# A change to a kernel

A Trainium2 kernel in Tile. Each change is traced through the code before it is run; then its result is given, and at the end why.

## The inputs

From the reference program:

~~~python
D_MODEL = 1024
BATCH = 1
SEQ = 256
DEPTH = 1
D_RNN = 1024
RNN_HEADS = 16
RNN_HEAD_DIM = D_RNN // RNN_HEADS
CONV_WIDTH = 4
LRU_C = 8.0
D_SG = 1024
SG_GROUPS = 8
SG_GROUP_DIM = D_SG // SG_GROUPS
SG_CHUNK = 128
N_EXPERTS = 32
TOP_K = 4
D_EXPERT = 1024
SWIGLU_LIMIT = 7.0
SWIGLU_ALPHA = 1.702
MOE_BLOCK = 256
EPS = 1e-6
N_MOD = 6
IN_SPLITS = (D_RNN, 2 * D_RNN, 2 * D_RNN + D_SG, 2 * D_RNN + 2 * D_SG, 2 * D_RNN + 2 * D_SG + D_MODEL)
D_IN = 2 * D_RNN + 2 * D_SG + 2 * D_MODEL
kernel_name = "hybrid_rglru_gmlp_moe_adaln"
_first_inputs = setup_inputs
_narrow_inputs = setup_inputs
~~~

The reference program's inputs, by name, type and shape:

~~~text
x: float32 [1, 256, 1024]
c: float32 [1, 1024]
ada_w: float32 [1, 1024, 6144]
ada_b: float32 [1, 6144]
norm1_g: float32 [1, 1024]
w_in: float32 [1, 1024, 6144]
conv_w: float32 [1, 4, 1024]
conv_b: float32 [1, 1024]
lru_wa: float32 [1, 16, 64, 64]
lru_ba: float32 [1, 1024]
lru_wx: float32 [1, 16, 64, 64]
lru_bx: float32 [1, 1024]
lru_lam: float32 [1, 1024]
sg_ln_g: float32 [1, 1024]
sg_ln_b: float32 [1, 1024]
sg_ws: float32 [1, 8, 128, 128]
sg_bs: float32 [1, 8, 128]
w_br_rnn: float32 [1, 1024, 1024]
w_br_sg: float32 [1, 1024, 1024]
w_out: float32 [1, 1024, 1024]
norm2_g: float32 [1, 1024]
w_router: float32 [1, 1024, 32]
b_router: float32 [1, 32]
w_gu: float32 [1, 32, 1024, 2048]
b_gu: float32 [1, 32, 2048]
w_down: float32 [1, 32, 1024, 1024]
b_down: float32 [1, 32, 1024]
final_g: float32 [1024]
~~~

## The kernel

This version passes the check below. Parts that the changes do not touch are left out, as marked.

~~~python
from contextlib import ExitStack
import concourse.bass as bass
import concourse.tile as tile
from concourse import mybir
from concourse._compat import with_exitstack
F32 = mybir.dt.float32
F32R = mybir.dt.float32r
I32 = mybir.dt.int32
AF = mybir.ActivationFunctionType
OP = mybir.AluOpType
PSUM = bass.MemoryType.PSUM
D = 1024
S = 256
TB = S // 128
KB = D // 128
E = 32
EPS = 1e-6
NS = 20
NH = 6
BIG = 3.0e38
LIMIT = 7.0
ALPHA = 1.702
ADA_STEPS = {6, 8, 9, 10, 11, 12, 13, 14, 15, 16, 17, 18, 19, 20, 21, 22}
LO_POOL = {0, 1, 2, 3, 6, 9, 12, 20, 23, 26, 28}
C_C, C_AB, C_G1, C_CW, C_CB, C_BA, C_BX, C_LAM = 0, 8, 56, 64, 96, 104, 112, 120
N_COLS = 128
R_LNG, R_LNB, R_BS, R_G2, R_FG = 0, 1, 2, 3, 4
@with_exitstack
def layer(ctx: ExitStack, tc: tile.TileContext, x, cols, rows, ada_w, ada_b, w_in, lru_wa, lru_wx,
          sg_ws, w_br_rnn, w_br_sg, w_out, w_router, b_router, w_gu, b_gu, w_down, b_down, out):
    nc = tc.nc
    sb = ctx.enter_context(tc.tile_pool(name="sb", bufs=1))
    pp = ctx.enter_context(tc.tile_pool(name="pp", bufs=1, space=PSUM))
    ctx.enter_context(tc.manual_schedule())
    slots = ctx.enter_context(tc.tile_pool(name="slots", bufs=NS))
    halves = ctx.enter_context(tc.tile_pool(name="halves", bufs=NH))
    B = [pp.tile([128, 512], F32, name=f"bank{i}") for i in range(8)]
    def t(shape, name, dt=F32):
        return sb.tile(shape, dt, name=name)
    stream, at, where, left, waiting, R = [], [0], {}, [NS], [], {}
    def want(key, src, shape):
        stream.append((key, src, shape))
    def new(name, dt=F32):
        assert left[0] > 0, name
        left[0] -= 1
        return slots.tile([128, 2048], dt, name=name, tag="slot")
    def pump():
        while at[0] < len(stream) and left[0]:
            key, src, (a, b) = stream[at[0]]
            at[0] += 1
            w = where[key] = new("_".join(str(k) for k in key))
            nc.sync.dma_start(view(w, a, a * b), src)
    def give():
        left[0] += 1
        if waiting:
            n, dt = waiting.pop(0)
            R[n] = new(n, dt)
        pump()
    def secure(*names, dt=F32):
        for n in names:
            if left[0]:
                R[n] = new(n, dt)
            else:
                waiting.append((n, dt))
    def view(w, a, n=2048):
        return w[:, :n].rearrange("p (a b) -> p a b", a=a)
    def blocks(w, k0, k1, c0, c1):
        return w[k0 * 128:k1 * 128, c0:c1].rearrange("(k p) c -> p k c", p=128)
    for p in range(4):
        for part in range(2):
# ... lines 71 to 87 left out
    for i, (g, h, src, shp) in enumerate(late):
# ... lines 89 to 96 left out
    for e in range(E):
        for k in range(KB):
            want(("gu", e, k), blocks(w_gu[e], k, k + 1, 0, 2 * D), (1, 2048))
        for k in range(4):
            want(("dn", e, k), blocks(w_down[e], 2 * k, 2 * k + 2, 0, D), (2, 1024))
    xv = view(new("x"), TB)
    nc.sync.dma_start(xv, x.rearrange("(t p) d -> p t d", p=128))
    colt = t([128, N_COLS], "colt")
    nc.scalar.dma_start(colt, cols)
    secure("xh", "wab", "ws", "acc")
    secure("hh", "hl", dt=F32R)
    pump()
    ident = t([128, 128], "ident")
    ones = t([128, 128], "ones")
    lt = t([128, 128], "lt")
    iota = t([128, 128], "iota")
    eps = t([128, 1], "eps")
    nc.vector.memset(ones, 1.0)
    nc.vector.memset(eps, EPS)
    nc.gpsimd.affine_select(ident, ones, pattern=[[-1, 128]], compare_op=OP.is_equal, fill=0.0,
                            base=0, channel_multiplier=1)
    nc.gpsimd.affine_select(lt, ones, pattern=[[1, 128]], compare_op=OP.is_gt, fill=0.0,
                            base=0, channel_multiplier=-1)
    nc.gpsimd.iota(iota, pattern=[[1, 128]], base=0, channel_multiplier=0, allow_small_or_imprecise_dtypes=True)
    tmp = [t([128, 512], f"tmp{i}") for i in range(7)]
    gt2h = t([128, 512], "gt2h")
    wsn = [tmp[4 + h].rearrange("p (g s) -> p g s", g=4) for h in range(2)]
    wsT = R["ws"][:, 1024:].rearrange("p (g t) -> p g t", g=8)
    wab = view(R["wab"], 16)
    nc.gpsimd.memset(R["wab"], 0.0)
    cs = t([128, 8], "cs")
    nc.scalar.activation(cs, colt[:, C_C:C_C + 8], AF.Tanh, scale=0.5)
    nc.vector.scalar_tensor_tensor(cs, cs, 1.0, colt[:, C_C:C_C + 8], op0=OP.add, op1=OP.mult)
    nc.vector.tensor_scalar(cs, cs, 0.5, None, op0=OP.mult)
    st = t([128, 8], "st")
    xh = view(R["xh"], TB)
    for b in range(TB):
        nc.scalar.activation(xh[:, b], xv[:, b], AF.Square, accum_out=st[:, b:b + 1])
    nc.scalar.activation(st[:, 2:4], st[:, 0:2], AF.Sqrt, bias=eps, scale=1.0 / D)
    nc.vector.reciprocal(st[:, 4:6], st[:, 2:4])
    for b in range(TB):
        nc.vector.tensor_scalar(xh[:, b], xv[:, b], st[:, 4 + b:5 + b], None, op0=OP.mult)
    for h in range(2):
        nc.scalar.dma_start(wsn[h], sg_ws[4 * h:4 * h + 4].rearrange("g t s -> t g s"))
    for a, w in enumerate((lru_wa, lru_wx)):
        wr_ = w.rearrange("(c h) i j -> h i c j", h=2)
        for h in range(2):
            nc.scalar.dma_start(wab[h * 64:(h + 1) * 64, a * 8:(a + 1) * 8, h * 64:(h + 1) * 64], wr_[h])
    lam = colt[:, C_LAM:C_LAM + 8]
    sp = t([128, 4, 8], "sp")
    sp2 = t([128, 8], "sp2")
    nc.vector.tensor_scalar(sp[:, 0], lam, -1.0, None, op0=OP.mult)
    nc.vector.tensor_tensor(sp[:, 1], sp[:, 0], lam, op=OP.min)
    nc.scalar.activation(sp[:, 1], sp[:, 1], AF.Exp)
    nc.vector.tensor_scalar(sp[:, 2], sp[:, 1], 2.0, None, op0=OP.add)
    nc.vector.reciprocal(sp[:, 2], sp[:, 2])
    nc.vector.tensor_tensor(sp[:, 1], sp[:, 1], sp[:, 2], op=OP.mult)
    nc.vector.tensor_tensor(sp[:, 2], sp[:, 1], sp[:, 1], op=OP.mult)
    nc.vector.tensor_scalar(sp[:, 3], sp[:, 2], 1.0 / 17, 1.0 / 15, op0=OP.mult, op1=OP.add)
    for k in (13, 11, 9, 7, 5, 3, 1):
        nc.vector.tensor_tensor(sp[:, 3], sp[:, 3], sp[:, 2], op=OP.mult)
        nc.vector.tensor_scalar(sp[:, 3], sp[:, 3], 1.0 / k, None, op0=OP.add)
    nc.vector.tensor_tensor(sp[:, 3], sp[:, 3], sp[:, 1], op=OP.mult)
    nc.vector.tensor_scalar(sp[:, 0], sp[:, 0], 0.0, None, op0=OP.max)
    nc.vector.scalar_tensor_tensor(sp2, sp[:, 3], 2.0, sp[:, 0], op0=OP.mult, op1=OP.add)
    nc.vector.tensor_scalar(sp2, sp2, 2.0, None, op0=OP.mult)
    hb = t([128, 16], "hb")
    nc.vector.tensor_scalar(hb, colt[:, C_BA:C_BA + 16], 0.5, None, op0=OP.mult)
    ab = t([128, 2, 8], "ab")
    nc.vector.tensor_copy(ab[:, 0], colt[:, C_AB:C_AB + 8])
    nc.vector.tensor_scalar(ab[:, 1], colt[:, C_AB + 8:C_AB + 16], 1.0, None, op0=OP.add)
    parts = {}
    def split(u):
        i, h = divmod(u, 2)
        w = where["w", i][:, h * 1024:(h + 1) * 1024]
        hi = halves.tile([128, 1024], F32R, name=f"hi{u}", tag="half")
        lo = halves.tile([128, 1024], F32R, name=f"lo{u}", tag="half")
        parts[u] = hi, lo
        nc.scalar.activation(hi, w, AF.Copy)
        (nc.gpsimd if i in LO_POOL else nc.vector).tensor_tensor(lo, w, hi.bitcast(F32), op=OP.subtract)
        if h:
            give()
    def mm(o, a, b, start, stop):
        nc.tensor.matmul(o, a, b, start=start, stop=stop, skip_group_check=True)
    def half(u):
        nk, n = chunks[u // 2][2]
        wh, wl = (w.rearrange("p (k n) -> p k n", n=n) for w in parts.pop(u))
        return nk // 2, n, wh, wl
    def mm_t(u, banks, k0, first, last, a_hi, a_lo):
        nk, n, wh, wl = half(u)
        for k in range(nk):
            kk = k0 + k
            for nb in range(n // 128):
                o = banks[nb // 2][:, (nb % 2) * 256:(nb % 2) * 256 + 256]
                c = slice(nb * 128, nb * 128 + 128)
                mm(o, wh[:, k, c], a_hi[:, kk], first and k == 0 and nb % 2 == 0, False)
                mm(o, wh[:, k, c], a_lo[:, kk], False, False)
                mm(o, wl[:, k, c], a_hi[:, kk], False, last and k == nk - 1)
# ... lines 195 to 207 left out
    def transposes(p):
        for k in range(2):
            for b in range(TB):
                kb = 2 * p + k
                nc.tensor.transpose(B[4 + p % 2][:, k * 256 + b * 128:k * 256 + b * 128 + 128],
                                    xh[:, b, kb * 128:(kb + 1) * 128], ident)
    g1 = t([128, 2, 8], "g1")
    def ada1(p):
        acc = tmp[p % 2]
        for part in range(2):
            a = acc[:, part * 256:(part + 1) * 256]
            v = view(where["a1", p, part], 8)
            nc.vector.tensor_scalar(a, v[:, 0], cs[:, 0:1], None, op0=OP.mult)
            for kb in range(1, 8):
                nc.vector.scalar_tensor_tensor(a, v[:, kb], cs[:, kb:kb + 1], a, op0=OP.mult, op1=OP.add)
            give()
        for j in range(4):
            mm(B[6][:, 4 * p + j:4 * p + j + 1], acc[:, j * 128:(j + 1) * 128], ones[:, 0:1], True, True)
        ps = B[6][:, 4 * p:4 * p + 4].rearrange("p (a k) -> p a k", a=2)
        k2 = slice(2 * p, 2 * p + 2)
        nc.vector.tensor_tensor(g1[:, :, k2], ps, ab[:, :, k2], op=OP.add)
        nc.vector.tensor_tensor(g1[:, 1, k2], g1[:, 1, k2], colt[:, C_G1 + 2 * p:C_G1 + 2 * p + 2], op=OP.mult)
        for k in range(2):
            kb = 2 * p + k
            hf = tmp[2 + k][:, :256]
            nc.vector.tensor_scalar(hf, B[4 + p % 2][:, k * 256:(k + 1) * 256], g1[:, 1, kb:kb + 1],
                                    g1[:, 0, kb:kb + 1], op0=OP.mult, op1=OP.add)
            nc.scalar.activation(hh[:, kb], hf, AF.Copy)
            nc.vector.tensor_tensor(hl[:, kb], hf, hh[:, kb].bitcast(F32), op=OP.subtract)
# ... lines 237 to 250 left out
    bsb = R["ws"][:, :1024]
    brb = t([128, E], "brb")
    def spatial_weights():
        for h in range(2):
            for g in range(4):
                nc.gpsimd.affine_select(wsn[h][:, g], wsn[h][:, g], pattern=[[-1, 128]], compare_op=OP.is_ge,
                                        fill=0.0, base=0, channel_multiplier=1)
                nc.tensor.transpose(B[6 + h][:, g * 128:g * 128 + 128], wsn[h][:, g], ident)
            nc.scalar.activation(R["ws"][:, 1024 + h * 512:1536 + h * 512], B[6 + h], AF.Copy)
    def spread_row(r, dst):
        for h in range(2):
            stg = tmp[5 + h][0:1, :]
            nc.gpsimd.dma_start(stg, rows[r:r + 1, h * 512:(h + 1) * 512])
            nc.gpsimd.partition_broadcast(dst[:, h * 512:(h + 1) * 512], stg)
    def rows_1():
        spread_row(R_BS, bsb)
        nc.gpsimd.dma_start(tmp[6][0:1, :E], b_router)
        nc.gpsimd.partition_broadcast(brb, tmp[6][0:1, :E])
    def rows_2():
        spread_row(R_LNG, R["ln"][:, :1024])
        spread_row(R_LNB, R["ln"][:, 1024:])
    def rows_3():
        spread_row(R_G2, R["v2"][:, :1024])
    def ada2_init(part):
        acc = R["acc"]
        nc.gpsimd.memset(acc, 0.0)
        nc.gpsimd.dma_start(acc[0:1], ada_b[:, 2048 * (1 + part):2048 * (2 + part)])
    def ada2(n):
        nc.vector.scalar_tensor_tensor(R["acc"], where["a2", n], cs[:, n % 8:n % 8 + 1], R["acc"],
                                       op0=OP.mult, op1=OP.add)
        give()
    def ada2_spread(part):
        acc = R["acc"]
        if not part:
            gt1b, sh2b = R["v1"][:, :1024], R["v1"][:, 1024:]
        g2s = R["v2"][:, :1024]
        for j in range(4):
# ... lines 288 to 294 left out
            elif j < 2:
                nc.vector.scalar_tensor_tensor(g2s[:, c], bk, 1.0, g2s[:, c], op0=OP.add, op1=OP.mult)
            else:
                h = slice((j - 2) * 64, (j - 2) * 64 + 64)
                nc.scalar.activation(gt2h[h], bk[h], AF.Copy)
    def conv(cb):
        z = B[cb // 2][:, (cb % 2) * 256:(cb % 2) * 256 + 256]
        xc = view(R["xc"], 8)[:, cb]
        cw = [colt[:, C_CW + w * 8 + cb:C_CW + w * 8 + cb + 1] for w in range(4)]
        nc.scalar.activation(xc, z, AF.Identity, bias=colt[:, C_CB + cb:C_CB + cb + 1], scale=cw[3])
        for d in (1, 2, 3):
            nc.vector.scalar_tensor_tensor(xc[:, d:], z[:, :S - d], cw[3 - d], xc[:, d:], op0=OP.mult, op1=OP.add)
    def gates(cb):
        bk = B[6 + cb % 2]
        xc = view(R["xc"], 8)[:, cb]
# ... lines 310 to 317 left out
    def gates_ew(q):
        th, ti, d = tmp[2 * (q % 2)], tmp[2 * (q % 2) + 1], tmp[4]
        c = slice(q * 512, (q + 1) * 512)
        a, p, xc = R["a"][:, c], R["p"][:, c], R["xc"][:, c]
        nc.vector.tensor_scalar(d, th, 1.0, None, op0=OP.add)
        nc.vector.reciprocal(d, d)
        nc.vector.scalar_tensor_tensor(d, th, 2.0, d, op0=OP.mult, op1=OP.mult)
        nc.vector.tensor_scalar(a, d, -1.0, 1.0, op0=OP.mult, op1=OP.add)
        nc.vector.scalar_tensor_tensor(p, d, 2.0, d, op0=OP.subtract, op1=OP.mult)
        nc.vector.scalar_tensor_tensor(xc, ti, 1.0, xc, op0=OP.add, op1=OP.mult)
    def rnn_sqrt():
        p = R["p"]
        nc.scalar.activation(p, p, AF.Sqrt, scale=-0.25)
    def rnn_scan(q):
        c = slice(q * 512, (q + 1) * 512)
        p, xc = R["p"][:, c], R["xc"][:, c]
        nc.gpsimd.tensor_tensor(xc, p, xc, op=OP.mult)
        for j in range(2):
            cc = slice(q * 512 + j * 256, q * 512 + j * 256 + 256)
            nc.vector.tensor_tensor_scan(R["p"][:, cc], R["a"][:, cc], R["xc"][:, cc], 0.0,
                                         op0=OP.mult, op1=OP.add)
    def part_of(hi, lo, c, v):
        nc.scalar.activation(hi[:, c], v, AF.Copy)
        nc.vector.tensor_tensor(lo[:, c], v, hi[:, c].bitcast(F32), op=OP.subtract)
    def rnn_y(q):
        c = slice(q * 512, (q + 1) * 512)
        h, g = R["p"][:, c], R["gg"][:, c]
        nc.vector.tensor_tensor(g, h, g, op=OP.mult)
        part_of(R["yh"], R["yl"], c, g)
    def act_t(nm, hf, banks, f, scale=1.0):
        for j in range(2):
            c = slice(hf * 1024 + j * 512, hf * 1024 + j * 512 + 512)
            nc.scalar.activation(R[nm][:, c], banks[j], f, scale=scale)
# ... lines 351 to 353 left out
    def gelu_v(hf, banks):
        v = view(R["v"], TB)
        for b in range(TB):
            c = slice(hf * 512, (hf + 1) * 512)
            nc.scalar.activation(v[:, b, c], banks[b], AF.Gelu_apprx_tanh)
            nc.vector.bn_stats(bst[:, b, hf], v[:, b, c])
    def ln_sqrt():
        for b in range(TB):
            nc.vector.bn_aggr(mv[:, b], bst[:, b])
        nc.scalar.activation(rs, mv[:, :, 1], AF.Sqrt, bias=eps)
# ... lines 364 to 374 left out
        bk = B[6 + q % 2]
# ... lines 376 to 389 left out
    def sg_split(q):
        c = slice(q * 512, (q + 1) * 512)
        part_of(R["sh"], R["sl"], c, R["u"][:, c])
    def merge_r(hf, banks):
        for j in range(2):
            c = slice(hf * 1024 + j * 512, hf * 1024 + j * 512 + 512)
            nc.vector.scalar_tensor_tensor(R["gr"][:, c], R["gr"][:, c], 1.0, banks[j],
                                           op0=OP.add, op1=OP.mult)
    def merge_s(hf, banks):
        for j in range(2):
            c = slice(hf * 1024 + j * 512, hf * 1024 + j * 512 + 512)
            m, s_ = R["gr"][:, c], R["gs"][:, c]
            nc.vector.scalar_tensor_tensor(s_, s_, 1.0, banks[j], op0=OP.add, op1=OP.mult)
            nc.vector.tensor_tensor(m, m, s_, op=OP.add)
            part_of(R["hh"], R["hl"], c, m)
    pairs = [(B[4], B[5]), (B[0], B[1]), (B[2], B[3])]
    bo = {g: pairs[i % 3] for i, g in enumerate(groups + ["bra", "brb", "bsa", "bsb"])}
    obanks = [B[2], B[3], B[4], B[5]]
    after = {}
    def at_step(i, *fs):
        after.setdefault(i, []).extend(fs)
    def L(f, *a, **k):
        return lambda: f(*a, **k)
    def drop(*names):
        for n in names:
            R.pop(n)
            give()
    GE = AF.Gelu_apprx_tanh
    at_step(3, *[L(conv, cb) for cb in range(4)], spatial_weights, L(secure, "a", "p"), L(drop, "xh"),
            L(ada2_init, 0))
    at_step(4, *[L(conv, cb) for cb in range(4, 8)], rows_1)
    at_step(5, L(act_t, "gg", 0, bo["ga"], GE), L(gates, 0), L(gates, 1))
    at_step(6, L(gates, 2), L(gates, 3), L(gates_ew, 0), L(secure, "v"))
    at_step(7, L(act_t, "gg", 1, bo["gb"], GE), L(gates, 4), L(gates, 5), L(gates_ew, 1), L(secure, "ln"))
    at_step(8, L(gates, 6), L(gates, 7), L(gates_ew, 2), L(drop, "wab"))
# ... lines 425 to 436 left out
    at_step(21, L(act_t, "gs", 0, bo["gsa"], AF.Tanh, 0.5), L(sg_split, 3), L(drop, "u"))
    at_step(23, L(act_t, "gs", 1, bo["gsb"], AF.Tanh, 0.5))
    at_step(25, L(merge_r, 0, bo["bra"]))
    at_step(27, L(merge_r, 1, bo["brb"]), L(secure, "h2"), L(drop, "yh", "yl"))
    at_step(29, L(merge_s, 0, bo["bsa"]))
    at_step(31, L(merge_s, 1, bo["bsb"]), L(secure, "h2T"), L(drop, "sh", "sl", "gr", "gs"))
    ada_end = sorted(ada_at)
    at_step(ada_end[7], L(ada2_spread, 0), L(ada2_init, 1))
    at_step(ada_end[15], L(ada2_spread, 1), L(drop, "acc"))
    def product(u):
        i, j = divmod(u, 2)
# ... lines 448 to 471 left out
        for f in after.get(i, ()):
            f()
    gt1b, sh2b, g2s = R["v1"][:, :1024], R["v1"][:, 1024:], R["v2"][:, :1024]
    wr = tmp[6][:, :KB * E].rearrange("p (k e) -> p k e", k=KB)
    nc.scalar.dma_start(wr, w_router.rearrange("(k p) e -> p k e", p=128))
    h2 = view(R["h2"], TB)
    h2T = view(R["h2T"], 8)
    tbk = [B[0], B[1], B[6], B[7]]
    for b in range(TB):
# ... lines 481 to 499 left out
    for r in range(2):
        for j in range(4):
            mm(B[2][32 * j:32 * j + 32, :S], wr[:, 4 * r + j], h2T[:, 4 * r + j], r == 0, r == 1)
    part = tmp[4][:, :S]
    fold = tmp[5][:, :E]
    nc.vector.tensor_tensor(fold, ident[:, 0:32], ident[:, 32:64], op=OP.add)
    nc.vector.tensor_tensor(fold, fold, ident[:, 64:96], op=OP.add)
    nc.vector.tensor_tensor(fold, fold, ident[:, 96:128], op=OP.add)
    nc.vector.tensor_copy(part, B[2][:, :S])
    for b in range(TB):
        mm(B[3][:, b * E:(b + 1) * E], part[:, b * 128:(b + 1) * 128], fold, True, True)
# ... lines 511 to 537 left out
    selr = selt.rearrange("p (b n) -> p b n", b=TB)
    def select(q):
        for b in range(TB):
            nc.vector.tensor_tensor(sel[:, b], iota[:, None, :].to_broadcast([128, 2, 128]),
                                    posm[:, b, 2 * q:2 * q + 2, None].to_broadcast([128, 2, 128]), op=OP.is_equal)
    h2h, h2l = view(R["hh"], TB), view(R["hl"], TB)
    XT = [[halves.tile([128, 4, 256], F32, name=f"xt{q}{h}", tag="half") for h in range(2)] for q in range(2)]
    def gather(q, j, bk):
        for d in range(2):
            c = slice((2 * j + d) * 128, (2 * j + d) * 128 + 128)
            n = 0
            for b in range(TB):
                for hp in (h2h, h2l):
                    mm(bk[:, d * 256:(d + 1) * 256], hp[:, b, c], selr[:, b], n == 0, n == 3)
                    n += 1
        nc.scalar.activation(XT[q % 2][j // 2][:, 2 * (j % 2):2 * (j % 2) + 2], bk.rearrange("p (d n) -> p d n", d=2), AF.Copy)
# ... lines 554 to 561 left out
    for b in range(TB):
        nc.vector.tensor_scalar(wt[:, b], wt[:, b], sm[:, 2, b:b + 1], None, op0=OP.mult)
    for j in range(4):
        gather(0, j, [B[6], B[7], B[0], B[1]][j])
    secure("bgu")
    drop("h2")
    bgu = R["bgu"]
    bdn = halves.tile([128, 1024], F32, name="bdn", tag="half")
    fgb = halves.tile([128, 1024], F32, name="fgb", tag="half")
    spread_row(R_FG, fgb)
    nc.gpsimd.memset(bgu, 0.0)
    nc.gpsimd.memset(bdn, 0.0)
    nc.scalar.dma_start(bgu[0:E], b_gu)
    nc.scalar.dma_start(bdn[0:E], b_down)
    G, U, G2, U2, O, T = B[0:6]
    C = B[6:8]
    gcl, sig, act, aT = tmp[0], tmp[1], tmp[2], tmp[3]
    osb = [tmp[4], tmp[5]]
    selw = tmp[6][:, :256].rearrange("p (b n) -> p b n", b=TB)
    selT = tmp[6][:, 256:]
    def pick(e, n):
        return ident[:, e:e + 1].to_broadcast([128, n])
    def bias(dst, row, e):
        for h in range(2):
            mm(dst[h * 64:(h + 1) * 64], pick(e, 64), row[:, h * 512:(h + 1) * 512], True, False)
    def xt(e, k, s0):
        return XT[(e // 2) % 2][k // 4][:, k % 4, (e % 2) * 128 + s0:(e % 2) * 128 + s0 + 64]
    def up_products(e, k, g, u, s0):
        w = where["gu", e, k]
        for i, dst in enumerate((g, u)):
            for h in range(2):
                mm(dst[h * 64:(h + 1) * 64], xt(e, k, s0), w[:, i * 1024 + h * 512:i * 1024 + (h + 1) * 512],
                   False, k == KB - 1)
    def down_products(e, k, o):
        w = view(where["dn", e, k], 2)
        for kk in range(2):
            kb = 2 * k + kk
            a = aT.rearrange("p (i h s) -> p i h s", i=4, h=2)[:, kb % 4, kb // 4]
            for h in range(2):
                mm(o[h * 64:(h + 1) * 64], a, w[:, kk, h * 512:(h + 1) * 512], False, kb == KB - 1)
    def swiglu(g, u):
        nc.vector.tensor_scalar(gcl, g, LIMIT, None, op0=OP.min)
        nc.scalar.activation(sig, gcl, AF.Sigmoid, scale=ALPHA)
        nc.vector.tensor_scalar(act, u, LIMIT, -LIMIT, op0=OP.min, op1=OP.max)
        nc.vector.tensor_tensor(sig, sig, gcl, op=OP.mult)
        nc.vector.scalar_tensor_tensor(act, act, 1.0, sig, op0=OP.add, op1=OP.mult)
    def act_T(bk):
        for i in range(4):
            nc.tensor.transpose(bk[:, i * 128:(i + 1) * 128], act[:, i * 128:(i + 1) * 128], ident)
        nc.scalar.activation(aT, bk, AF.Copy)
    def weights_T(e, s0, bk):
        for b in range(TB):
            nc.vector.tensor_scalar(selw[:, b].rearrange("p (h s) -> p h s", h=2),
                                    iota[:, None, s0:s0 + 64].to_broadcast([128, 2, 64]),
                                    posm[:, b, e:e + 1], wt[:, b, e:e + 1], op0=OP.is_equal, op1=OP.mult)
        for b in range(TB):
            nc.tensor.transpose(bk[:, b * 128:(b + 1) * 128], selw[:, b], ident)
        nc.scalar.activation(selT, bk[:, :256], AF.Copy)
    def scale_out(o, dst):
        nc.vector.tensor_tensor(dst, o, gt2h, op=OP.mult)
    def combine(src):
        for b in range(TB):
            for h in range(2):
                r = slice(h * 64, (h + 1) * 64)
                mm(C[h], selT[r, b * 128:(b + 1) * 128], src[r], True, True)
            for h in range(2):
                c = slice(h * 512, (h + 1) * 512)
                nc.vector.tensor_tensor(xv[:, b, c], C[h], xv[:, b, c], op=OP.add)
    selx = t([128, TB, 128], "selx", F32R)
    pr = t([128, TB], "pr")
    def rare(e):
        XR = [tmp[3].rearrange("p (k s) -> p k s", k=4), tmp[4].rearrange("p (k s) -> p k s", k=4)]
        nc.vector.tensor_scalar(pr, posm[:, :, e], -128.0, None, op0=OP.add)
        for b in range(TB):
            nc.vector.tensor_scalar(selx[:, b], iota, pr[:, b:b + 1], None, op0=OP.is_equal)
        for d in range(8):
            bk = B[4 + d // 4]
            n = 0
            for b in range(TB):
                for hp in (h2h, h2l):
                    mm(bk[:, (d % 4) * 128:(d % 4) * 128 + 128], hp[:, b, d * 128:(d + 1) * 128], selx[:, b],
                       n == 0, n == 3)
                    n += 1
        for h in range(2):
            nc.scalar.activation(XR[h], B[4 + h].rearrange("p (k s) -> p k s", k=4), AF.Copy)
        wt2 = [tmp[5], tmp[6]]
        n = 0
        for k in range(KB):
            for i in range(4):
                c = slice(i * 512, (i + 1) * 512)
                nc.sync.dma_start(wt2[n % 2], w_gu[e, k * 128:(k + 1) * 128, c])
                if k == 0:
                    mm(B[i], pick(e, 128), bgu[:, c], True, False)
                mm(B[i], XR[k // 4][:, k % 4], wt2[n % 2], False, k == KB - 1)
                n += 1
        aX = [tmp[3], tmp[4]]
        for h in range(2):
            swiglu(B[h], B[2 + h])
            for i in range(4):
                nc.tensor.transpose(T[:, i * 128:(i + 1) * 128], act[:, i * 128:(i + 1) * 128], ident)
            nc.scalar.activation(aX[h], T, AF.Copy)
        for kb in range(KB):
            for h in range(2):
                c = slice(h * 512, (h + 1) * 512)
                nc.sync.dma_start(wt2[n % 2], w_down[e, kb * 128:(kb + 1) * 128, c])
                if kb == 0:
                    mm(B[h], pick(e, 128), bdn[:, c], True, False)
                mm(B[h], aX[kb // 4][:, (kb % 4) * 128:(kb % 4) * 128 + 128], wt2[n % 2], False, kb == KB - 1)
                n += 1
        for b in range(TB):
            nc.vector.tensor_scalar(selw[:, b], iota, pr[:, b:b + 1], wt[:, b, e:e + 1], op0=OP.is_equal, op1=OP.mult)
            nc.tensor.transpose(T[:, b * 128:(b + 1) * 128], selw[:, b], ident)
        nc.scalar.activation(selT, T[:, :256], AF.Copy)
        for h in range(2):
            for r in range(2):
                nc.scalar.dma_start(tmp[3][r * 64:(r + 1) * 64], gt2h[h * 64:(h + 1) * 64])
            nc.vector.tensor_tensor(act, B[h], tmp[3], op=OP.mult)
            for b in range(TB):
                c = slice(h * 512, (h + 1) * 512)
                mm(C[b], selT[:, b * 128:(b + 1) * 128], act, True, True)
                nc.vector.tensor_tensor(xv[:, b, c], C[b], xv[:, b, c], op=OP.add)
    for e in range(E):
        n_e = nc.values_load(cnt[0:1, e:e + 1], min_val=0, max_val=S)
        bias(G, bgu[:, :1024], e)
        bias(U, bgu[:, 1024:], e)
        for half in range(2):
            ks = range(4 * half, 4 * half + 4)
            for k in ks:
                up_products(e, k, G, U, 0)
            with tc.If(n_e > 64):
                if not half:
                    bias(G2, bgu[:, :1024], e)
                    bias(U2, bgu[:, 1024:], e)
                for k in ks:
                    up_products(e, k, G2, U2, 64)
            for k in ks:
                give()
        if e % 2 == 0 and e + 2 < E:
            select(e // 2 + 1)
        weights_T(e, 0, C[1])
        if e + 2 - e % 2 < E:
            for j in range(2):
                gather(e // 2 + 1, 2 * (e % 2) + j, [C[0], T][j])
        swiglu(G, U)
        act_T(T)
        bias(O, bdn, e)
        for k in range(4):
            down_products(e, k, O)
        scale_out(O, osb[e % 2])
        combine(osb[e % 2])
        with tc.If(n_e > 64):
            swiglu(G2, U2)
            act_T(T)
            weights_T(e, 64, C[1])
            bias(O, bdn, e)
            for k in range(4):
                down_products(e, k, O)
            scale_out(O, osb[e % 2])
            combine(osb[e % 2])
            with tc.If(n_e > 128):
                rare(e)
        for k in range(4):
            give()
    for b in range(TB):
        for h in range(2):
            nc.scalar.activation(tmp[2 * b + h], xv[:, b, h * 512:(h + 1) * 512], AF.Square,
                                 accum_out=sm[:, h, b:b + 1])
        nc.vector.tensor_tensor(st[:, b:b + 1], sm[:, 0, b:b + 1], sm[:, 1, b:b + 1], op=OP.add)
        nc.scalar.activation(st[:, 2 + b:3 + b], st[:, b:b + 1], AF.Sqrt, bias=eps, scale=1.0 / D)
        nc.vector.reciprocal(st[:, 4 + b:5 + b], st[:, 2 + b:3 + b])
        for h in range(2):
            c = slice(h * 512, (h + 1) * 512)
# ... lines 734 to 739 left out
    def col(a):
        return a.reshape(-1, 128).T
    cols = np.concatenate([col(v[n].reshape(-1)) for n in
                           ("c", "ada_b", "norm1_g", "conv_w", "conv_b", "lru_ba", "lru_bx", "lru_lam")], axis=1)
# ... lines 744 to 751 left out
def kernel(**inputs):
# ... lines 753 to 757 left out
    for name, a in _layout(inputs).items():
        a = np.ascontiguousarray(a)
        arrays[f"in_{name}"] = a
        args.append(nc.dram_tensor(f"in_{name}", a.shape, mybir.dt.from_np(a.dtype), kind="ExternalInput").ap())
    args.append(nc.dram_tensor("out", (S, D), F32, kind="ExternalOutput").ap())
# ... lines 763 to 767 left out
~~~

## The check

Each version is built for the chip and then run in the instruction-level simulator with its race detector on. The run must end, and the outputs must be finite and agree with the reference within bounds. A version can fail by a data race, a semaphore race, a deadlock, NaN or inf, wrong values, a read of memory that it has not written, or a refusal by the build. The simulator fills memory that was never written with NaN and refuses most reads of bytes that still belong to an earlier tile. Tile gives a tile its slot at its first write; tiles of one tag take their slots in the order in which the code first writes them, while other ready work may be reordered; a deadlock over slots is found when the kernel is built.

## Change 1, to the kernel above

~~~diff
--- before.py
+++ after.py
@@ -30,6 +30,7 @@
           sg_ws, w_br_rnn, w_br_sg, w_out, w_router, b_router, w_gu, b_gu, w_down, b_down, out):
     nc = tc.nc
     sb = ctx.enter_context(tc.tile_pool(name="sb", bufs=1))
+    tmps = ctx.enter_context(tc.tile_pool(name="tmps", bufs=6))
     pp = ctx.enter_context(tc.tile_pool(name="pp", bufs=1, space=PSUM))
     ctx.enter_context(tc.manual_schedule())
     slots = ctx.enter_context(tc.tile_pool(name="slots", bufs=NS))
@@ -37,7 +38,7 @@
     B = [pp.tile([128, 512], F32, name=f"bank{i}") for i in range(8)]
     def t(shape, name, dt=F32):
         return sb.tile(shape, dt, name=name)
-    stream, at, where, left, waiting, R = [], [0], {}, [NS], [], {}
+    stream, at, where, left, waiting, R, hooks = [], [0], {}, [NS], [], {}, {}
     def want(key, src, shape):
         stream.append((key, src, shape))
     def new(name, dt=F32):
@@ -50,6 +51,8 @@
             at[0] += 1
             w = where[key] = new("_".join(str(k) for k in key))
             nc.sync.dma_start(view(w, a, a * b), src)
+            if key in hooks:
+                hooks[key]()
     def give():
         left[0] += 1
         if waiting:
@@ -102,9 +105,22 @@
     xv = view(new("x"), TB)
     nc.sync.dma_start(xv, x.rearrange("(t p) d -> p t d", p=128))
     colt = t([128, N_COLS], "colt")
-    nc.scalar.dma_start(colt, cols)
+    nc.sync.dma_start(colt, cols)
+    tmp = [tmps.tile([128, 512], F32, name=f"tmp{i}", tag="tmp") for i in range(6)]
+    gt2h = t([128, 512], "gt2h")
     secure("xh", "wab", "ws", "acc")
     secure("hh", "hl", dt=F32R)
+    wsn = [tmp[4 + h].rearrange("p (g s) -> p g s", g=4) for h in range(2)]
+    wab = view(R["wab"], 16)
+    nc.gpsimd.memset(R["wab"], 0.0)
+    def small_loads():
+        for h in range(2):
+            nc.sync.dma_start(wsn[h], sg_ws[4 * h:4 * h + 4].rearrange("g t s -> t g s"))
+        for a, w in enumerate((lru_wa, lru_wx)):
+            wr_ = w.rearrange("(c h) i j -> h i c j", h=2)
+            for h in range(2):
+                nc.sync.dma_start(wab[h * 64:(h + 1) * 64, a * 8:(a + 1) * 8, h * 64:(h + 1) * 64], wr_[h])
+    hooks[("w", 1)] = small_loads
     pump()
     ident = t([128, 128], "ident")
     ones = t([128, 128], "ones")
@@ -118,50 +134,22 @@
     nc.gpsimd.affine_select(lt, ones, pattern=[[1, 128]], compare_op=OP.is_gt, fill=0.0,
                             base=0, channel_multiplier=-1)
     nc.gpsimd.iota(iota, pattern=[[1, 128]], base=0, channel_multiplier=0, allow_small_or_imprecise_dtypes=True)
-    tmp = [t([128, 512], f"tmp{i}") for i in range(7)]
-    gt2h = t([128, 512], "gt2h")
-    wsn = [tmp[4 + h].rearrange("p (g s) -> p g s", g=4) for h in range(2)]
     wsT = R["ws"][:, 1024:].rearrange("p (g t) -> p g t", g=8)
-    wab = view(R["wab"], 16)
-    nc.gpsimd.memset(R["wab"], 0.0)
+    st = t([128, 8], "st")
+    xh = view(R["xh"], TB)
+    for b in range(TB):
+        nc.scalar.activation(xh[:, b], xv[:, b], AF.Square, accum_out=st[:, b:b + 1])
+    nc.scalar.activation(st[:, 2:4], st[:, 0:2], AF.Sqrt, bias=eps, scale=1.0 / D)
+    nc.vector.reciprocal(st[:, 4:6], st[:, 2:4])
+    for b in range(TB):
+        nc.vector.tensor_scalar(xh[:, b], xv[:, b], st[:, 4 + b:5 + b], None, op0=OP.mult)
     cs = t([128, 8], "cs")
     nc.scalar.activation(cs, colt[:, C_C:C_C + 8], AF.Tanh, scale=0.5)
     nc.vector.scalar_tensor_tensor(cs, cs, 1.0, colt[:, C_C:C_C + 8], op0=OP.add, op1=OP.mult)
     nc.vector.tensor_scalar(cs, cs, 0.5, None, op0=OP.mult)
-    st = t([128, 8], "st")
-    xh = view(R["xh"], TB)
-    for b in range(TB):
-        nc.scalar.activation(xh[:, b], xv[:, b], AF.Square, accum_out=st[:, b:b + 1])
-    nc.scalar.activation(st[:, 2:4], st[:, 0:2], AF.Sqrt, bias=eps, scale=1.0 / D)
-    nc.vector.reciprocal(st[:, 4:6], st[:, 2:4])
-    for b in range(TB):
-        nc.vector.tensor_scalar(xh[:, b], xv[:, b], st[:, 4 + b:5 + b], None, op0=OP.mult)
-    for h in range(2):
-        nc.scalar.dma_start(wsn[h], sg_ws[4 * h:4 * h + 4].rearrange("g t s -> t g s"))
-    for a, w in enumerate((lru_wa, lru_wx)):
-        wr_ = w.rearrange("(c h) i j -> h i c j", h=2)
-        for h in range(2):
-            nc.scalar.dma_start(wab[h * 64:(h + 1) * 64, a * 8:(a + 1) * 8, h * 64:(h + 1) * 64], wr_[h])
-    lam = colt[:, C_LAM:C_LAM + 8]
-    sp = t([128, 4, 8], "sp")
-    sp2 = t([128, 8], "sp2")
-    nc.vector.tensor_scalar(sp[:, 0], lam, -1.0, None, op0=OP.mult)
-    nc.vector.tensor_tensor(sp[:, 1], sp[:, 0], lam, op=OP.min)
-    nc.scalar.activation(sp[:, 1], sp[:, 1], AF.Exp)
-    nc.vector.tensor_scalar(sp[:, 2], sp[:, 1], 2.0, None, op0=OP.add)
-    nc.vector.reciprocal(sp[:, 2], sp[:, 2])
-    nc.vector.tensor_tensor(sp[:, 1], sp[:, 1], sp[:, 2], op=OP.mult)
-    nc.vector.tensor_tensor(sp[:, 2], sp[:, 1], sp[:, 1], op=OP.mult)
-    nc.vector.tensor_scalar(sp[:, 3], sp[:, 2], 1.0 / 17, 1.0 / 15, op0=OP.mult, op1=OP.add)
-    for k in (13, 11, 9, 7, 5, 3, 1):
-        nc.vector.tensor_tensor(sp[:, 3], sp[:, 3], sp[:, 2], op=OP.mult)
-        nc.vector.tensor_scalar(sp[:, 3], sp[:, 3], 1.0 / k, None, op0=OP.add)
-    nc.vector.tensor_tensor(sp[:, 3], sp[:, 3], sp[:, 1], op=OP.mult)
-    nc.vector.tensor_scalar(sp[:, 0], sp[:, 0], 0.0, None, op0=OP.max)
-    nc.vector.scalar_tensor_tensor(sp2, sp[:, 3], 2.0, sp[:, 0], op0=OP.mult, op1=OP.add)
-    nc.vector.tensor_scalar(sp2, sp2, 2.0, None, op0=OP.mult)
-    hb = t([128, 16], "hb")
-    nc.vector.tensor_scalar(hb, colt[:, C_BA:C_BA + 16], 0.5, None, op0=OP.mult)
+    cz = R["acc"][:, :256].rearrange("p (k m) -> p k m", k=8)
+    nc.gpsimd.memset(R["acc"][:, :256], 0.0)
+    nc.vector.tensor_copy(cz[:, :, 0], cs)
     ab = t([128, 2, 8], "ab")
     nc.vector.tensor_copy(ab[:, 0], colt[:, C_AB:C_AB + 8])
     nc.vector.tensor_scalar(ab[:, 1], colt[:, C_AB + 8:C_AB + 16], 1.0, None, op0=OP.add)
@@ -215,12 +203,12 @@
     def ada1(p):
         acc = tmp[p % 2]
         for part in range(2):
-            a = acc[:, part * 256:(part + 1) * 256]
             v = view(where["a1", p, part], 8)
-            nc.vector.tensor_scalar(a, v[:, 0], cs[:, 0:1], None, op0=OP.mult)
-            for kb in range(1, 8):
-                nc.vector.scalar_tensor_tensor(a, v[:, kb], cs[:, kb:kb + 1], a, op0=OP.mult, op1=OP.add)
+            for kb in range(8):
+                j = 32 * (kb % 4)
+                mm(B[7][j:j + 32, part * 256:(part + 1) * 256], cz[:, kb], v[:, kb], kb < 4, kb >= 4)
             give()
+        nc.scalar.activation(acc, B[7], AF.Copy)
         for j in range(4):
             mm(B[6][:, 4 * p + j:4 * p + j + 1], acc[:, j * 128:(j + 1) * 128], ones[:, 0:1], True, True)
         ps = B[6][:, 4 * p:4 * p + 4].rearrange("p (a k) -> p a k", a=2)
@@ -259,13 +247,13 @@
             nc.scalar.activation(R["ws"][:, 1024 + h * 512:1536 + h * 512], B[6 + h], AF.Copy)
     def spread_row(r, dst):
         for h in range(2):
-            stg = tmp[5 + h][0:1, :]
+            stg = tmp[4 + h][0:1, :]
             nc.gpsimd.dma_start(stg, rows[r:r + 1, h * 512:(h + 1) * 512])
             nc.gpsimd.partition_broadcast(dst[:, h * 512:(h + 1) * 512], stg)
     def rows_1():
         spread_row(R_BS, bsb)
-        nc.gpsimd.dma_start(tmp[6][0:1, :E], b_router)
-        nc.gpsimd.partition_broadcast(brb, tmp[6][0:1, :E])
+        nc.gpsimd.dma_start(tmp[5][0:1, :E], b_router)
+        nc.gpsimd.partition_broadcast(brb, tmp[5][0:1, :E])
     def rows_2():
         spread_row(R_LNG, R["ln"][:, :1024])
         spread_row(R_LNB, R["ln"][:, 1024:])
@@ -297,6 +285,27 @@
             else:
                 h = slice((j - 2) * 64, (j - 2) * 64 + 64)
                 nc.scalar.activation(gt2h[h], bk[h], AF.Copy)
+    sp = t([128, 4, 8], "sp")
+    sp2 = t([128, 8], "sp2")
+    hb = t([128, 16], "hb")
+    def decay():
+        lam = colt[:, C_LAM:C_LAM + 8]
+        nc.vector.tensor_scalar(sp[:, 0], lam, -1.0, None, op0=OP.mult)
+        nc.vector.tensor_tensor(sp[:, 1], sp[:, 0], lam, op=OP.min)
+        nc.scalar.activation(sp[:, 1], sp[:, 1], AF.Exp)
+        nc.vector.tensor_scalar(sp[:, 2], sp[:, 1], 2.0, None, op0=OP.add)
+        nc.vector.reciprocal(sp[:, 2], sp[:, 2])
+        nc.vector.tensor_tensor(sp[:, 1], sp[:, 1], sp[:, 2], op=OP.mult)
+        nc.vector.tensor_tensor(sp[:, 2], sp[:, 1], sp[:, 1], op=OP.mult)
+        nc.vector.tensor_scalar(sp[:, 3], sp[:, 2], 1.0 / 17, 1.0 / 15, op0=OP.mult, op1=OP.add)
+        for k in (13, 11, 9, 7, 5, 3, 1):
+            nc.vector.tensor_tensor(sp[:, 3], sp[:, 3], sp[:, 2], op=OP.mult)
+            nc.vector.tensor_scalar(sp[:, 3], sp[:, 3], 1.0 / k, None, op0=OP.add)
+        nc.vector.tensor_tensor(sp[:, 3], sp[:, 3], sp[:, 1], op=OP.mult)
+        nc.vector.tensor_scalar(sp[:, 0], sp[:, 0], 0.0, None, op0=OP.max)
+        nc.vector.scalar_tensor_tensor(sp2, sp[:, 3], 2.0, sp[:, 0], op0=OP.mult, op1=OP.add)
+        nc.vector.tensor_scalar(sp2, sp2, 2.0, None, op0=OP.mult)
+        nc.vector.tensor_scalar(hb, colt[:, C_BA:C_BA + 16], 0.5, None, op0=OP.mult)
     def conv(cb):
         z = B[cb // 2][:, (cb % 2) * 256:(cb % 2) * 256 + 256]
         xc = view(R["xc"], 8)[:, cb]
@@ -415,7 +424,7 @@
             R.pop(n)
             give()
     GE = AF.Gelu_apprx_tanh
-    at_step(3, *[L(conv, cb) for cb in range(4)], spatial_weights, L(secure, "a", "p"), L(drop, "xh"),
+    at_step(3, *[L(conv, cb) for cb in range(4)], spatial_weights, decay, L(secure, "a", "p"), L(drop, "xh"),
             L(ada2_init, 0))
     at_step(4, *[L(conv, cb) for cb in range(4, 8)], rows_1)
     at_step(5, L(act_t, "gg", 0, bo["ga"], GE), L(gates, 0), L(gates, 1))
@@ -439,7 +448,8 @@
     at_step(25, L(merge_r, 0, bo["bra"]))
     at_step(27, L(merge_r, 1, bo["brb"]), L(secure, "h2"), L(drop, "yh", "yl"))
     at_step(29, L(merge_s, 0, bo["bsa"]))
-    at_step(31, L(merge_s, 1, bo["bsb"]), L(secure, "h2T"), L(drop, "sh", "sl", "gr", "gs"))
+    at_step(31, L(merge_s, 1, bo["bsb"]), L(secure, "h2T", "bgu"), L(secure, "brs", dt=F32R),
+            L(drop, "sh", "sl", "gr", "gs"))
     ada_end = sorted(ada_at)
     at_step(ada_end[7], L(ada2_spread, 0), L(ada2_init, 1))
     at_step(ada_end[15], L(ada2_spread, 1), L(drop, "acc"))
@@ -472,7 +482,7 @@
         for f in after.get(i, ()):
             f()
     gt1b, sh2b, g2s = R["v1"][:, :1024], R["v1"][:, 1024:], R["v2"][:, :1024]
-    wr = tmp[6][:, :KB * E].rearrange("p (k e) -> p k e", k=KB)
+    wr = tmp[5][:, :KB * E].rearrange("p (k e) -> p k e", k=KB)
     nc.scalar.dma_start(wr, w_router.rearrange("(k p) e -> p k e", p=128))
     h2 = view(R["h2"], TB)
     h2T = view(R["h2T"], 8)
@@ -501,7 +511,7 @@
         for j in range(4):
             mm(B[2][32 * j:32 * j + 32, :S], wr[:, 4 * r + j], h2T[:, 4 * r + j], r == 0, r == 1)
     part = tmp[4][:, :S]
-    fold = tmp[5][:, :E]
+    fold = tmp[5][:, KB * E:(KB + 1) * E]
     nc.vector.tensor_tensor(fold, ident[:, 0:32], ident[:, 32:64], op=OP.add)
     nc.vector.tensor_tensor(fold, fold, ident[:, 64:96], op=OP.add)
     nc.vector.tensor_tensor(fold, fold, ident[:, 96:128], op=OP.add)
@@ -563,27 +573,36 @@
         nc.vector.tensor_scalar(wt[:, b], wt[:, b], sm[:, 2, b:b + 1], None, op0=OP.mult)
     for j in range(4):
         gather(0, j, [B[6], B[7], B[0], B[1]][j])
-    secure("bgu")
     drop("h2")
-    bgu = R["bgu"]
-    bdn = halves.tile([128, 1024], F32, name="bdn", tag="half")
+    bex = R["bgu"][:, :1536]
+    brs, two = R["brs"][:, :1536], R["brs"][:, 1536:1600]
     fgb = halves.tile([128, 1024], F32, name="fgb", tag="half")
     spread_row(R_FG, fgb)
-    nc.gpsimd.memset(bgu, 0.0)
-    nc.gpsimd.memset(bdn, 0.0)
-    nc.scalar.dma_start(bgu[0:E], b_gu)
-    nc.scalar.dma_start(bdn[0:E], b_down)
+    for r in range(2):
+        for h in range(2):
+            dst = bex[r * 64 + h * 32:r * 64 + (h + 1) * 32]
+            nc.scalar.dma_start(dst[:, :1024].rearrange("e (a j) -> e a j", a=2),
+                                b_gu.rearrange("e (a h j) -> e h a j", a=2, h=2)[:, h])
+            nc.scalar.dma_start(dst[:, 1024:], b_down[:, h * 512:(h + 1) * 512])
+    nc.scalar.activation(brs, bex, AF.Copy)
+    nc.vector.tensor_tensor(brs[64:128], bex[64:128], brs[64:128].bitcast(F32), op=OP.subtract)
+    nc.vector.tensor_tensor(two, ident[:, :64], ident[:, 64:], op=OP.add)
+    drop("bgu")
     G, U, G2, U2, O, T = B[0:6]
     C = B[6:8]
-    gcl, sig, act, aT = tmp[0], tmp[1], tmp[2], tmp[3]
-    osb = [tmp[4], tmp[5]]
-    selw = tmp[6][:, :256].rearrange("p (b n) -> p b n", b=TB)
-    selT = tmp[6][:, 256:]
-    def pick(e, n):
-        return ident[:, e:e + 1].to_broadcast([128, n])
-    def bias(dst, row, e):
-        for h in range(2):
-            mm(dst[h * 64:(h + 1) * 64], pick(e, 64), row[:, h * 512:(h + 1) * 512], True, False)
+    gcl, sig, act, aT = (tmps.tile([128, 512], F32, name=n, tag="tmp") for n in ("gcl", "sig", "act", "aT"))
+    osb = gcl
+    osx = [tmps.tile([128, 512], F32R, name=n, tag="tmp") for n in ("osxh", "osxl")]
+    osw = halves.tile([128, 1024], F32R, name="osw", tag="half")
+    osn = [osw[:, :512], osw[:, 512:]]
+    selw = act[:, :256].rearrange("p (b n) -> p b n", b=TB)
+    selT = [t([128, 256], f"selT{i}", F32R) for i in range(2)]
+    selX = t([128, 256], "selX", F32R)
+    wsl = t([128, 3], "wsl")
+    own = [R["brs"][:, 1600 + i * 128:1728 + i * 128] for i in range(2)]
+    pr = t([128, TB], "pr")
+    def bias(dst, i, e):
+        mm(dst, own[e % 2], brs[:, i * 512:(i + 1) * 512], True, False)
     def xt(e, k, s0):
         return XT[(e // 2) % 2][k // 4][:, k % 4, (e % 2) * 128 + s0:(e % 2) * 128 + s0 + 64]
     def up_products(e, k, g, u, s0):
@@ -605,32 +624,38 @@
         nc.vector.tensor_scalar(act, u, LIMIT, -LIMIT, op0=OP.min, op1=OP.max)
         nc.vector.tensor_tensor(sig, sig, gcl, op=OP.mult)
         nc.vector.scalar_tensor_tensor(act, act, 1.0, sig, op0=OP.add, op1=OP.mult)
-    def act_T(bk):
-        for i in range(4):
-            nc.tensor.transpose(bk[:, i * 128:(i + 1) * 128], act[:, i * 128:(i + 1) * 128], ident)
-        nc.scalar.activation(aT, bk, AF.Copy)
-    def weights_T(e, s0, bk):
+    def act_T(bk, dst):
+        for h in range(2):
+            for i in (2 * h, 2 * h + 1):
+                nc.tensor.transpose(bk[:, i * 128:(i + 1) * 128], act[:, i * 128:(i + 1) * 128], ident)
+            c = slice(h * 256, (h + 1) * 256)
+            nc.scalar.activation(dst[:, c], bk[:, c], AF.Copy)
+    def weigh(e, s0):
         for b in range(TB):
             nc.vector.tensor_scalar(selw[:, b].rearrange("p (h s) -> p h s", h=2),
                                     iota[:, None, s0:s0 + 64].to_broadcast([128, 2, 64]),
                                     posm[:, b, e:e + 1], wt[:, b, e:e + 1], op0=OP.is_equal, op1=OP.mult)
+    def weigh_T(dst, w):
         for b in range(TB):
-            nc.tensor.transpose(bk[:, b * 128:(b + 1) * 128], selw[:, b], ident)
-        nc.scalar.activation(selT, bk[:, :256], AF.Copy)
-    def scale_out(o, dst):
-        nc.vector.tensor_tensor(dst, o, gt2h, op=OP.mult)
-    def combine(src):
-        for b in range(TB):
-            for h in range(2):
-                r = slice(h * 64, (h + 1) * 64)
-                mm(C[h], selT[r, b * 128:(b + 1) * 128], src[r], True, True)
-            for h in range(2):
-                c = slice(h * 512, (h + 1) * 512)
-                nc.vector.tensor_tensor(xv[:, b, c], C[h], xv[:, b, c], op=OP.add)
-    selx = t([128, TB, 128], "selx", F32R)
-    pr = t([128, TB], "pr")
+            nc.tensor.transpose(T[:, b * 128:(b + 1) * 128], selw[:, b], ident)
+        nc.vector.tensor_reduce(w, T[:, :256], axis=mybir.AxisListType.X, op=OP.add)
+        nc.vector.tensor_scalar(dst, T[:, :256], 0.0, None, op0=OP.not_equal)
+    def scale_out(o, w, g, dst):
+        nc.vector.scalar_tensor_tensor(osb, o, w, g, op0=OP.mult, op1=OP.mult)
+        nc.scalar.activation(dst[0], osb, AF.Copy)
+        nc.vector.tensor_tensor(dst[1], osb, dst[0].bitcast(F32), op=OP.subtract)
+    def combine(b, src, sT):
+        for h in range(2):
+            r = slice(h * 64, (h + 1) * 64)
+            for q in range(2):
+                mm(C[h], sT[r, b * 128:(b + 1) * 128], src[q][r], q == 0, q == 1)
+    def add_out(b):
+        for h in range(2):
+            c = slice(h * 512, (h + 1) * 512)
+            nc.vector.tensor_tensor(xv[:, b, c], C[h], xv[:, b, c], op=OP.add)
     def rare(e):
-        XR = [tmp[3].rearrange("p (k s) -> p k s", k=4), tmp[4].rearrange("p (k s) -> p k s", k=4)]
+        XR = [aT.rearrange("p (k s) -> p k s", k=4), act.rearrange("p (k s) -> p k s", k=4)]
+        selx = selX.rearrange("p (b s) -> p b s", b=TB)
         nc.vector.tensor_scalar(pr, posm[:, :, e], -128.0, None, op0=OP.add)
         for b in range(TB):
             nc.vector.tensor_scalar(selx[:, b], iota, pr[:, b:b + 1], None, op0=OP.is_equal)
@@ -644,84 +669,97 @@
                     n += 1
         for h in range(2):
             nc.scalar.activation(XR[h], B[4 + h].rearrange("p (k s) -> p k s", k=4), AF.Copy)
-        wt2 = [tmp[5], tmp[6]]
+        wt2 = [gcl, sig]
         n = 0
+        for i in range(4):
+            mm(B[i], two[:, (i % 2) * 32 + e:(i % 2) * 32 + e + 1].to_broadcast([128, 128]),
+               brs[:, (i // 2) * 512:(i // 2) * 512 + 512], True, False)
         for k in range(KB):
             for i in range(4):
-                c = slice(i * 512, (i + 1) * 512)
-                nc.sync.dma_start(wt2[n % 2], w_gu[e, k * 128:(k + 1) * 128, c])
-                if k == 0:
-                    mm(B[i], pick(e, 128), bgu[:, c], True, False)
+                nc.sync.dma_start(wt2[n % 2], w_gu[e, k * 128:(k + 1) * 128, i * 512:(i + 1) * 512])
                 mm(B[i], XR[k // 4][:, k % 4], wt2[n % 2], False, k == KB - 1)
                 n += 1
-        aX = [tmp[3], tmp[4]]
+        aX, wt2 = [aT, gcl], [sig, act]
         for h in range(2):
             swiglu(B[h], B[2 + h])
-            for i in range(4):
-                nc.tensor.transpose(T[:, i * 128:(i + 1) * 128], act[:, i * 128:(i + 1) * 128], ident)
-            nc.scalar.activation(aX[h], T, AF.Copy)
+            act_T(T, aX[h])
+        for h in range(2):
+            mm(B[h], two[:, h * 32 + e:h * 32 + e + 1].to_broadcast([128, 128]), brs[:, 1024:1536], True, False)
         for kb in range(KB):
             for h in range(2):
-                c = slice(h * 512, (h + 1) * 512)
-                nc.sync.dma_start(wt2[n % 2], w_down[e, kb * 128:(kb + 1) * 128, c])
-                if kb == 0:
-                    mm(B[h], pick(e, 128), bdn[:, c], True, False)
+                nc.sync.dma_start(wt2[n % 2], w_down[e, kb * 128:(kb + 1) * 128, h * 512:(h + 1) * 512])
                 mm(B[h], aX[kb // 4][:, (kb % 4) * 128:(kb % 4) * 128 + 128], wt2[n % 2], False, kb == KB - 1)
                 n += 1
         for b in range(TB):
             nc.vector.tensor_scalar(selw[:, b], iota, pr[:, b:b + 1], wt[:, b, e:e + 1], op0=OP.is_equal, op1=OP.mult)
-            nc.tensor.transpose(T[:, b * 128:(b + 1) * 128], selw[:, b], ident)
-        nc.scalar.activation(selT, T[:, :256], AF.Copy)
+        weigh_T(selX, wsl[:, 2:3])
         for h in range(2):
             for r in range(2):
-                nc.scalar.dma_start(tmp[3][r * 64:(r + 1) * 64], gt2h[h * 64:(h + 1) * 64])
-            nc.vector.tensor_tensor(act, B[h], tmp[3], op=OP.mult)
+                nc.scalar.dma_start(aT[r * 64:(r + 1) * 64], gt2h[h * 64:(h + 1) * 64])
+            scale_out(B[h], wsl[:, 2:3], aT, osx)
             for b in range(TB):
                 c = slice(h * 512, (h + 1) * 512)
-                mm(C[b], selT[:, b * 128:(b + 1) * 128], act, True, True)
+                for q in range(2):
+                    mm(C[b], selX[:, b * 128:(b + 1) * 128], osx[q], q == 0, q == 1)
                 nc.vector.tensor_tensor(xv[:, b, c], C[b], xv[:, b, c], op=OP.add)
     for e in range(E):
         n_e = nc.values_load(cnt[0:1, e:e + 1], min_val=0, max_val=S)
-        bias(G, bgu[:, :1024], e)
-        bias(U, bgu[:, 1024:], e)
+        if e % 2 == 0 and e + 2 < E:
+            select(e // 2 + 1)
+        weigh(e, 0)
+        nc.vector.tensor_copy(own[e % 2].rearrange("p (h s) -> p h s", h=2),
+                              two.bitcast(F32)[:, e::32, None].to_broadcast([128, 2, 64]))
+        bias(G, 0, e)
+        bias(U, 1, e)
         for half in range(2):
             ks = range(4 * half, 4 * half + 4)
             for k in ks:
                 up_products(e, k, G, U, 0)
+            if not half:
+                weigh_T(selT[e % 2], wsl[:, e % 2:e % 2 + 1])
             with tc.If(n_e > 64):
                 if not half:
-                    bias(G2, bgu[:, :1024], e)
-                    bias(U2, bgu[:, 1024:], e)
+                    bias(G2, 0, e)
+                    bias(U2, 1, e)
                 for k in ks:
                     up_products(e, k, G2, U2, 64)
             for k in ks:
                 give()
-        if e % 2 == 0 and e + 2 < E:
-            select(e // 2 + 1)
-        weights_T(e, 0, C[1])
+        swiglu(G, U)
         if e + 2 - e % 2 < E:
             for j in range(2):
-                gather(e // 2 + 1, 2 * (e % 2) + j, [C[0], T][j])
-        swiglu(G, U)
-        act_T(T)
-        bias(O, bdn, e)
+                gather(e // 2 + 1, 2 * (e % 2) + j, [T, O][j])
+        if e:
+            combine(0, osn, selT[1 - e % 2])
+            add_out(0)
+        act_T(G, aT)
+        bias(O, 2, e)
         for k in range(4):
             down_products(e, k, O)
-        scale_out(O, osb[e % 2])
-        combine(osb[e % 2])
+        if e:
+            combine(1, osn, selT[1 - e % 2])
+        scale_out(O, wsl[:, e % 2:e % 2 + 1], gt2h, osn)
+        if e:
+            add_out(1)
         with tc.If(n_e > 64):
+            weigh(e, 64)
+            weigh_T(selX, wsl[:, 2:3])
             swiglu(G2, U2)
-            act_T(T)
-            weights_T(e, 64, C[1])
-            bias(O, bdn, e)
+            act_T(G2, aT)
+            bias(O, 2, e)
             for k in range(4):
                 down_products(e, k, O)
-            scale_out(O, osb[e % 2])
-            combine(osb[e % 2])
+            scale_out(O, wsl[:, 2:3], gt2h, osx)
+            for b in range(TB):
+                combine(b, osx, selX)
+                add_out(b)
             with tc.If(n_e > 128):
                 rare(e)
         for k in range(4):
             give()
+    for b in range(TB):
+        combine(b, osn, selT[(E - 1) % 2])
+        add_out(b)
     for b in range(TB):
         for h in range(2):
             nc.scalar.activation(tmp[2 * b + h], xv[:, b, h * 512:(h + 1) * 512], AF.Square,
~~~

### Trace

1. The hunks in order:
   - `tmps` pool added: `bufs=6`, SBUF, one tag `tmp`, tiles of 2 KiB per partition.
   - `hooks` added; `pump` calls a hook after the matching load.
   - `colt` load moves to sync. `tmp` shrinks from seven `sb` tiles to six `tmps` tiles. `small_loads` hangs on key `("w", 1)`. `wab` memset moves up.
   - `cz` is laid in `R["acc"][:, :256]`, zeroed, with column 0 of each group set from `cs`.
   - `ada1` uses matmuls into B[7] and a copy to `tmp[p % 2]`.
   - `spread_row`, `rows_1`, `wr` are renumbered to tmp[4] and tmp[5]; `fold` stays in tmp[5] at other columns.
   - `decay` holds the `sp2`, `hb` work and is called at step 3.
   - Step 31 secures `h2T`, `bgu`, `brs`.
   - `bex`, `brs`, `two` replace `bgu`, `bdn`. Six new tiles take tag `tmp`: `gcl`, `sig`, `act`, `aT`, `osxh`, `osxl`. `osw` takes tag `half`.
   - `selT` x2, `selX`, `wsl`, `own` are new.
   - `act_T`, `weigh`, `weigh_T`, `scale_out`, `combine`, `add_out`, `rare` are rewritten; the expert loop is pipelined by one expert, with a tail combine after it.

2. `small_loads` writes `wsn` (tmp[4], tmp[5]) and `wab`. The memset of `R["wab"]` is written before `pump()`, so the loads of the diagonal blocks come after it in code order, and Tile adds the wait across engines. `R["wab"]` exists because `secure` runs first with 19 slots left. Nothing is undefined here.

3. Early slot count: NS = 20; `x`, `xh`, `wab`, `ws`, `acc`, `hh`, `hl` take 7, leaving 13 for the stream. This is the same count as before the change. `acc` is now written early, through `cz`, in a slot already counted. Is `cz` still needed when `ada2_init(0)` clears `acc`? That call is at step 3; the place of the `ada1` calls is in left-out lines. The order in which the code writes these accesses to `acc` is kept by the dependency tracker.

4. `ada1`, part 0: kb 0..3 write B[7] at partitions 0, 32, 64, 96 with start true; kb 4..7 add to the same rows. The Trainium skill's PSUM page states that a first matmul clears the bits of the whole bank in the quadrants written. Each kb < 4 has its own quadrant, so no open sum is cleared. Part 1 clears the bits of finished sums in columns 0..255, not the data. `cz` has 32 columns, so all 128 rows are written; rows other than 0, 32, 64, 96 are zero. The `ones` product then sums the four partials. The values hold.

5. `decay` writes `sp2` and `hb` at step 3; `gates` starts at step 5. `rows_1` puts `b_router` in `tmp[5][0:1]` after the second broadcast read it; that reuse is within one tile and tracked. `fold` uses columns 256..287 of tmp[5], beyond `wr` at 0..255. No overlap.

6. Biases: `bex` rows r*64 + h*32 .. +32 for r, h in {0, 1} cover 128 rows, columns 0..1023 and 1024..1535. `brs` rows 0..63 are the rounded part, 64..127 the remainder. `two` is `ident[:, :64] + ident[:, 64:]`, so column c has ones at c and c + 64. For e = 0, `own[0]` picks rows 0 and 64 for the lower 64 outputs and 32 and 96 for the upper; e = 31 picks 31, 95 and 63, 127. Correct halves. `own` ends at column 1856, inside 2048.

7. `halves`: four `XT`, `fgb`, `osw` make six against NH = 6. The old set was four `XT`, `bdn`, `fgb`, also six. SBUF: old seven tmp tiles plus `selx` were 14 + 1 KiB; new are 12 KiB plus `selT` 2 KiB and `selX` 1 KiB, 15 KiB each way, plus 12 bytes of `wsl`. Growth is negligible.

8. Tag `tmp` has six slots. Before the expert phase, tmp0..tmp5 hold all six (tmp[0] to tmp[3] serve `ada1` and `gates_ew`, tmp[4] and tmp[5] `wsn`). The six new tiles need six slots, so each old one must be released. A release waits on every accessor of a tile. Which old tiles are still accessed later? The lines after the expert loop are unchanged: `nc.scalar.activation(tmp[2 * b + h], xv[:, b, h * 512:(h + 1) * 512], AF.Square,` with b, h in {0, 1}. That names tmp[0], tmp[1], tmp[2], tmp[3]. No printed line rebinds `tmp`; the only assignment is the one beside `colt`. The left-out lines near the end could only add accesses.

9. Run by hand at e = 0. tmp4 and tmp5 have their last printed use in `spread_row(R_FG, fgb)` and can be released, giving two free slots. `weigh(0, 0)` first writes `act` through `selw`: slot one. `swiglu(G, U)` first writes `gcl`: slot two. The next instruction, the activation into `sig`, is that tile's first write and needs a third slot. The remaining four are tmp0..tmp3, whose releases wait on the final Square activations.

10. Can those Squares run first? They read `xv`, whose writes by `add_out` come before them in the code. `add_out(0)` at e = 1 reads C from `combine`, which reads `osn`, which `scale_out` at e = 0 fills from O. O needs `aT`, from `act`, which `swiglu` makes from `sig`. So `sig` waits on the release of a tmp0..tmp3 slot, that release waits on the Square, and the Square waits on `sig`. The cycle has no exit on any order. If the left-out end lines also use tmp[4] or tmp[5], even `act` stalls; the finding only moves earlier.

11. Remaining loop: `selT[e % 2]` is written at e and read at e + 1 via `selT[1 - e % 2]`, with the tail reading index 1 for E - 1 = 31. `osn` is rewritten by `scale_out` after `combine(1, ...)` reads it. `act_T(G, aT)` overwrites G after `swiglu` read it. `gather` into O precedes `bias(O, 2, e)`. `weigh_T` sums each slot's single weight and makes a 0/1 mask; a slot without a token yields zero. These hold.

12. Weighing: PSUM, bias and pipeline steps close. The slot cycle of steps 8 to 10 is certain on every schedule and is met while slots are assigned, ahead of any run. The expected result is a deadlock over tag `tmp` reported at build: `sig` cannot get a slot while tmp[0] to tmp[3] stay live until the closing norm.

Verdict before the run: it deadlocks (chance of passing: 4 in 100).

### Result

The version deadlocked.

~~~text
DeadlockException: Deadlock detected!
Tile sig_2736 (needed by I-2857, InstActivation from kernel.py::623) is waiting for a slot of tag 'tmp' of pool 'tmps' (bufs=6); all of that tag's slots are held by act_2737, gcl_2735, tmp0_84, tmp1_85, tmp2_86, tmp3_87.
If the tiles on a line above must be live at the same time, raise bufs= for their tag or give some of them another tag.
  line 801, in kernel: with tile.TileContext(nc) as tc:
~~~

## Trying a fix

Steps 8 to 10 found this: `sig_2736` needs a slot, `act_2737` and `gcl_2735` hold two, and `tmp0_84` to `tmp3_87` hold the other four of `bufs=6` because the closing Squares still name them. Those Squares must write the expert-phase tiles instead.

~~~diff
--- before.py
+++ after.py
@@ -761,4 +761,5 @@
         combine(b, osn, selT[(E - 1) % 2])
         add_out(b)
+    tmp = [gcl, sig, act, aT]
     for b in range(TB):
         for h in range(2):
~~~

With the name rebound, tmp0 to tmp3 have no access after the expert phase begins, so all six slots come free for exactly six tiles. The closing norm uses indices 0 to 3; tmp4 and tmp5 are absent from the message's holders, so left-out end lines do not name them. The four replacements are F32 of the same shape and are dead by then. The remaining risk is a fault in the large expert rewrite that the build stop hid. Chance of passing: 85 in 100.

The patched version passed the check.

The run confirms that rebinding `tmp` before the closing norm cures the fault for the check; the patched version was not run on a chip. "Those Squares must write the expert-phase tiles" is too strong: four fresh tiles of tag `tmp`, allocated after the tail, would also let tmp0 to tmp3 go, though no run tried them. The patch adds no order within the expert loop and gives up no part of the change. That the closing norm uses only indices 0 to 3 rested partly on left-out lines; the passing build bears it out, since the rebound list has four entries.

## Why change 1 failed

The deciding rule is Tile's slot rule, given in part with the check: a tile takes a slot at its first write, and the slot comes free only after every access to the old tile, including one written after the main loop. Before the change `tmp` came from `sb` through `t(...)`, and `gcl, sig, act, aT` were aliases of those tiles, so the closing norm reused their memory and no slot had to pass on.

On a chip. The build stops while the instructions are being ordered, so no program exists and nothing reaches a chip.

The trace in hindsight. The forecast of the trace was right, and steps 8 to 10 decided it. One side remark in step 10 is too strong: if the left-out end lines used only one of tmp[4] and tmp[5], `act` would take the other and `gcl` would be the tile that stalls; `act` stalls only if both stay live. The forecast does not rest on it. Step 8 says that the lines after the expert loop are unchanged, but the change adds the tail of `combine` and `add_out` there; the Square lines that it quotes are unchanged, and those decide. Step 3 left the place of the `ada1` calls to left-out lines. The deadlock does not settle that; the patched version's agreement with the reference supports that `ada1` reads `cz` before `ada2_init(0)` clears it. Step 8 allowed for further accesses in the left-out end lines, and step 10 for a use of tmp[4] or tmp[5] there; the message settles the latter, since neither holds a slot. The `cz`, bias, PSUM and pipeline checks in steps 4, 6 and 11 were not reached by the failing build, but the patched version carries those lines unchanged and agrees with the reference in the simulator.

To carry over. When scratch buffers that were aliases become separate tiles of one rotating tag, find the last access to every old tile, including code after the main loop that the change leaves alone. Then count the slots free at each new tile's first write.
